# A change to a kernel

A Trainium2 kernel in Tile. Each change is traced through the code before it is run; then its result is given, and at the end why.

## The inputs

From the reference program:

~~~python
D_MODEL = 1024
BATCH = 1
SEQ = 512
DEPTH = 2
CHUNK = 64
Q_BLOCK = 128
N_A_LAYERS = DEPTH // 2
N_B_LAYERS = DEPTH - N_A_LAYERS
SSM_GROUP = 16
N_GROUPS = D_MODEL // SSM_GROUP
SSM_STATE = 64
HEAD_DIM = 64
N_HEADS = D_MODEL // HEAD_DIM
D_FF = 2816
CONV_W = 3
EPS = 1e-6
DT_MIN = 1e-3
DT_MAX = 1e-1
N_B_LAYERS_2 = DEPTH // 2
N_A_LAYERS_2 = DEPTH - N_B_LAYERS_2
SSM_EXPAND = 2
SSM_D_INNER = SSM_EXPAND * D_MODEL
SSM_HEAD_DIM = 64
SSM_HEADS = SSM_D_INNER // SSM_HEAD_DIM
SSM_GROUPS = 8
SSM_HEADS_PER_GROUP = SSM_HEADS // SSM_GROUPS
SSM_STATE_2 = 128
SSM_CONV = 4
SSM_CONV_DIM = SSM_D_INNER + 2 * SSM_GROUPS * SSM_STATE_2
SSM_IN_DIM = 2 * SSM_D_INNER + 2 * SSM_GROUPS * SSM_STATE_2 + SSM_HEADS
SSD_CHUNK = CHUNK
DIFF_HEAD_DIM = 64
DIFF_V_DIM = 2 * DIFF_HEAD_DIM
DIFF_HEADS = D_MODEL // DIFF_V_DIM
DIFF_WIDTH = DIFF_HEADS * DIFF_V_DIM
KV_DIM = DIFF_HEADS * 2 * DIFF_HEAD_DIM + DIFF_WIDTH
ALIBI_MAX_EXP = 8.0
EPS_2 = 1e-5
def setup_inputs(seed=0):
    out = dict(first_inputs(seed))
    for name, value in second_inputs(seed + 1).items():
        if name != "x":
            out[name + "_2"] = value
    return out
def setup_inputs(seed=0):
    import zlib
    import numpy as np
    out = dict(_drawn_inputs(seed))
    spreads = {}
    factors = {'a_norm': 4.833,
     'a_lam_re': 8.0,
     'kv_norm': 4.156,
     'k_norm': 8.0,
     'b_norm': 8.0,
     'b_q_norm': 8.0,
     'ffn_conv_b': 3.42,
     'a_conv_b_2': 6.801,
     'a_d_skip_2': 3.691,
     'kv_norm_g_2': 4.271,
     'b_norm_g_2': 4.195,
     'b_lambda_2': 8.0,
     'b_sub_g_2': 7.287}
    for name, (base, spread) in spreads.items():
        noise = np.random.default_rng([zlib.crc32(name.encode()), seed]).standard_normal(out[name].shape)
        drawn = base * np.exp(spread * noise) if base else spread * noise
        out[name] = __import__('jax').numpy.asarray(drawn.astype(out[name].dtype))
    for name, factor in factors.items():
        out[name] = (out[name] * factor).astype(out[name].dtype)
    return out
~~~

## The kernel

This version passes the check below. Parts that the changes do not touch are left out, as marked.

~~~python
import math
from contextlib import ExitStack
import numpy as np
import concourse.bass as bass
import concourse.tile as tile
from concourse import mybir
F32 = mybir.dt.float32
F32R = mybir.dt.float32r
BF16 = mybir.dt.bfloat16
I32 = mybir.dt.int32
AF = mybir.ActivationFunctionType
ALU = mybir.AluOpType
AX = mybir.AxisListType
PSUM = bass.MemoryType.PSUM
P = 128
T = 512
D = 1024
KD = D // P
# ... lines 19 to 21 left out
EPS2 = 1e-5
# ... lines 23 to 25 left out
def weave(main, side):
# ... lines 27 to 35 left out
    if main is not None:
        for _ in main:
            pass
def run(gen):
    for _ in gen:
        pass
class Net:
    def __init__(self, ctx, tc, a, out):
# ... lines 44 to 48 left out
        self.xp = pool("xs", 1)
        self.wraw = pool("wraw", 3)
        self.whl = pool("whl", 4)
        self.small = pool("small", 4)
# ... lines 53 to 59 left out
        self.slot, self.due = 0, {}
        self.pending = []
        self.h, self.xh, self.xl = [None] * 8, [None] * 8, [None] * 8
# ... lines 63 to 66 left out
    def consts(self):
        nc = self.nc
        c = self.load("cst", [P, P + 1])
        self.ident = c[:, 0:P]
        self.sgn = c[:, P : P + 1]
        self.ones = self.const.tile([P, P], F32, name="ones")
        nc.gpsimd.memset(self.ones, 1.0)
    def ps(self, name):
        return self.psp.tile([P, 512], F32, tag="ps", name=name)
    def wput(self, src, kk, n, gain=None, pool=False):
# ... lines 77 to 82 left out
        self.wseq.append(load)
# ... lines 84 to 88 left out
    def wgate(self):
        self.wseq.append(None)
# ... lines 91 to 102 left out
    def wfetch(self, into=None, eng=None):
        while len(self.wloads) < 2 and self.wpos < len(self.wseq):
# ... lines 105 to 109 left out
            self.wloads.append(self.wseq[self.wpos]())
            self.wpos += 1
        if self.wloads:
            self.wready.append(self.wloads.pop(0)(into, eng))
        return bool(self.wloads)
    def wget(self, n=1, ahead=3):
# ... lines 116 to 118 left out
        for _ in range(n):
# ... lines 120 to 124 left out
    def mm3(self, ps, pairs, first=True, last=True):
        nc = self.nc
        n = len(pairs)
        for i, (lh, ll, rh, rl) in enumerate(pairs):
            nc.tensor.matmul(ps, lh, rh, start=first and i == 0, stop=False)
            nc.tensor.matmul(ps, lh, rl, start=False, stop=False)
            nc.tensor.matmul(ps, ll, rh, start=False, stop=last and i == n - 1)
# ... lines 132 to 136 left out
    def at(self, n, f):
        self.due.setdefault(max(n, self.slot), []).append(f)
# ... lines 139 to 142 left out
    def g_tr(self, w, name, done, c0=0, xs=None, ps=None, ks=None, last=True):
# ... lines 144 to 147 left out
        xh, xl = xs or (self.xh, self.xl)
        for q in range(0, len(ks), 2):
            part = ks[q : q + 2]
            self.mm3(ps, [(w[k][0][:, c0 : c0 + P], w[k][1][:, c0 : c0 + P], xh[k], xl[k]) for k in part],
                     first and q == 0, last and q + 2 >= len(ks))
# ... lines 153 to 157 left out
    def g_nat(self, w, done, n=256, lag=0):
        tiles = []
        for i in range(4):
            tiles.append(self.ps(f"nat{i}")[:, 0:n])
            ts = slice(i * P, (i + 1) * P)
            self.mm3(tiles[i], [(self.xh[k][:, ts], self.xl[k][:, ts], *w[k]) for k in range(8)])
# ... lines 164 to 169 left out
    def tr_tile(self, w, name, c0=0, xs=None):
        r = []
        run(self.g_tr(w, name, r.append, c0, xs))
# ... lines 173 to 179 left out
    def out_tiles(self, pool, n):
        if n < 4:
            return (pool.tile([P, T], F32R, tag=f"oh{n}", name="oh"), pool.tile([P, T], F32R, tag=f"ol{n}", name="ol"))
        return (self.xp.tile([P, T], F32R, tag=f"xh{n}", name="oh"), self.xp.tile([P, T], F32R, tag=f"xl{n}", name="ol"))
# ... lines 184 to 188 left out
        xs = ([t[0] for t in outs[o : o + n]], [t[1] for t in outs[o : o + n]])
# ... lines 190 to 194 left out
    def g_out_early(self, outs, held, o=4, n=2):
        xs = ([t[0] for t in outs[o : o + n]], [t[1] for t in outs[o : o + n]])
        for q in range(2):
            w = self.wget(ahead=1)
            for r in range(2):
                ps = yield from self.g_tr(w, "po", None, r * P, xs, None, range(n), False)
                held.append((w, ps))
    def out_last(self, outs, held, post, o=4, n=2):
        xs = ([t[0] for t in outs[o : o + 4]], [t[1] for t in outs[o : o + 4]])
# ... lines 204 to 232 left out
    def rsqrt(self, m, n, tag, out=None):
        y = self.small.tile([P, n], F32, tag=f"rsy{n}", name=f"y_{tag}")
        t = self.small.tile([P, n], F32, tag=f"rst{n}", name=f"t_{tag}")
# ... lines 236 to 240 left out
    def square(self, j, perm=False, eng=None):
# ... lines 242 to 244 left out
        if j == 0:
            self.ssq = self.rp.tile([P, T], F32, tag="ssq", name="ssq")
            nc.scalar.activation(out=v(self.ssq), in_=h, func=AF.Square)
        else:
            sq = self.rp.tile([P, T], F32, tag=f"sq{j % 2}", name="sq")
            nc.scalar.activation(out=v(sq), in_=h, func=AF.Square)
            (eng or (nc.vector if j == 7 else nc.gpsimd)).tensor_tensor(out=self.ssq, in0=self.ssq, in1=sq, op=ALU.add)
    def split_x(self, j, gain=None, perm=False):
        nc = self.nc
        hi = self.xp.tile([P, T], F32R, tag=f"xh{j}", name=f"xh{j}")
        lo = self.xp.tile([P, T], F32R, tag=f"xl{j}", name=f"xl{j}")
        self.xh[j], self.xl[j] = hi, lo
# ... lines 257 to 263 left out
        else:
            g = gain[:, j : j + 1]
            nc.scalar.mul(out=hi, in_=h, mul=g)
            nc.vector.scalar_tensor_tensor(out=lo, in0=h, scalar=g, in1=hi.bitcast(F32),
                                           op0=ALU.mult, op1=ALU.subtract)
    def stats_rows(self, eps):
        nc = self.nc
        ps = self.ps("ps_ssq")
        for i in range(4):
            nc.tensor.matmul(ps[:, i : i + 1], self.ssq[:, i * P : (i + 1) * P], self.ones[:, 0:1],
                             start=True, stop=True)
        m = self.small.tile([P, 4], F32, tag="ms", name="ms")
        nc.vector.tensor_scalar(out=m, in0=ps[:, 0:4], scalar1=1.0 / D, scalar2=eps, op0=ALU.mult, op1=ALU.add)
        self.rsqrt(m, 4, "n", self.rn)
        nc.vector.tensor_scalar(out=self.rn2, in0=self.rn, scalar1=0.5, scalar2=None, op0=ALU.mult)
    def stats_bcast(self):
        nc = self.nc
        dg = self.rp.tile([P, 4, P], F32, tag="sq0", name="diag")
        nc.vector.tensor_tensor(out=dg, in0=self.ident.unsqueeze(1).to_broadcast([P, 4, P]),
                                in1=self.rn.unsqueeze(2).to_broadcast([P, 4, P]), op=ALU.mult)
        pb = self.ps("pb")
        nc.tensor.matmul(pb, self.ones, dg.rearrange("p i t -> p (i t)"), start=True, stop=True)
        nc.vector.tensor_copy(self.rb, pb)
    def stats(self, eps, bcast=True, skip=None):
        self.rn = self.small.tile([P, 4], F32, tag="rn", name="rn")
        self.rn2 = self.small.tile([P, 4], F32, tag="rn2", name="rn2")
        todo = [lambda: self.stats_rows(eps)]
        if bcast:
            self.rb = self.rp.tile([P, T], F32, tag="rb", name="rb")
            todo.append(self.stats_bcast)
# ... lines 294 to 307 left out
    def pair_inputs(self, pool, tmp, k, gain):
# ... lines 309 to 314 left out
        nc.scalar.mul(out=r, in_=x[:, R], mul=g0)
# ... lines 316 to 338 left out
    def ffn_body(self, i, gain, post, wk, ap, wc):
        nc, tc, at = self.nc, self.tc, self.at
# ... lines 341 to 346 left out
        parts = [[] for _ in range(6)]
        weights = [{} for _ in range(NF)]
# ... lines 349 to 353 left out
        def mul(e, o, x, y):
            e.tensor_tensor(out=o, in0=x, in1=y, op=ALU.mult)
# ... lines 356 to 394 left out
        def act(f, b, gp, scaled, val):
            gc = []
            def tap0():
                gc.append(wk.tile([P, T], F32, tag="gc", name="gc"))
# ... lines 399 to 404 left out
            def product():
                mul(v, gc[0], gc[0], self.rb)
                mul(v, gc[0], gc[0], val())
            def high():
                h_, l_ = (ap.tile([P, T], F32R, tag=t, name=t) for t in ("ah", "al"))
                parts[f // 4].append((h_, l_))
# ... lines 411 to 427 left out
        def pair(f):
# ... lines 429 to 442 left out
            act(f, b, lambda: gp, lambda: mul(v, gp[:, 2:], gp[:, 2:], self.rb), lambda: val)
# ... lines 444 to 454 left out
        x11, x21, x22 = ([(self.xh[k][:, c], self.xl[k][:, c]) for k in range(k0, k0 + 4)]
# ... lines 456 to 462 left out
        def scaled():
            first.append(padded())
            mul(v, first[0][:, 2:], pg, self.rb)
        act(0, base[0], lambda: first[0], scaled, lambda: pv)
        E = mybir.EngineType
        with tc.manual_schedule(engines={E.PE, E.DVE, E.Activation, E.Pool}):
            for f in range(1, NF):
                base.append(self.slot)
# ... lines 471 to 485 left out
        xs = tuple([t[r] for t in parts[5]] for r in range(2))
# ... lines 487 to 527 left out
    def s5_setup(self, wa, wk, par, start, mid):
# ... lines 529 to 546 left out
        c2 = float(np.float32(np.round((2 * math.pi - c1) * 2**23) / 2**23))
        c2 = float(np.uint32(np.float32(2 * math.pi - c1).view(np.uint32) & np.uint32(0xFFFFF000)).view(np.float32))
# ... lines 549 to 598 left out
        for x, n in ((er, "erh"), (ei, "eih")):
# ... lines 600 to 604 left out
            eh.append(y)
        er, ei = eh
        ph = []
        for n in range(8):
# ... lines 609 to 615 left out
            if n >= 2:
                ph.append((fr, fi))
# ... lines 618 to 656 left out
    def s5_u12(self, wk, b, t):
        t["u12"] = tuple(self.s5tmp.tile([P, 4, 8, 8], F32, tag=f"u{n}", name="u") for n in range(2))
        _, as_, bc_, bs = self.s5_phases(b)
# ... lines 660 to 674 left out
    def s5_phase(self, wk, b, t):
        ch = wk.tile([P, 2, 4, 8, 8], F32, tag="ch", name="ch")
        ac, _, bc_, bs = self.s5_phases(b)
# ... lines 678 to 690 left out
    def s5_turn(self, t):
# ... lines 692 to 694 left out
        for q in range(2):
            pt = self.ps("pt_v")
            for g in range(4):
                nc.tensor.transpose(pt[:, g * P : (g + 1) * P],
                                    vt[:, 4 * q + g].rearrange("p s h -> p (s h)"), self.ident)
# ... lines 700 to 710 left out
    def s5_lt(self, b, t):
# ... lines 712 to 715 left out
        nc.gpsimd.tensor_tensor(out=dd, in0=self.ident[0:16, 0:16].unsqueeze(1).to_broadcast([16, 8, 16]),
# ... lines 717 to 722 left out
    def s5_u(self, wk, b, t, n1):
# ... lines 724 to 726 left out
        for q in range(2):
            pu = self.ps("pu")
            for g in range(4):
                nc.tensor.transpose(pu[0:64, P * g : P * g + P],
                                    n1[:, 8 * (b % 4) + 4 * q + g].rearrange("c i h -> c (i h)"), self.ident)
# ... lines 732 to 734 left out
    def s5_swap(self, wk, src, name):
        nc = self.nc
        o = self.s5late.tile([P, 512], F32, tag="sw", name=name)
        for r in range(2):
            nc.scalar.mul(out=o[64 * r : 64 * r + 64], in_=src[64 - 64 * r : 128 - 64 * r], mul=1.0 - 2.0 * r)
# ... lines 740 to 768 left out
    def s5_y(self, t):
# ... lines 770 to 772 left out
        for q in range(2):
            py = self.ps("py")
            t["py"].append(py)
# ... lines 776 to 786 left out
    def s5_z(self, wk, b, t):
# ... lines 788 to 790 left out
        for s in range(8):
            nc.tensor.transpose(pz[:, 64 * s : 64 * s + 64], n2[:, s].rearrange("c g h -> c (g h)"),
                                self.ident[0:64, 0:64])
        t["ge"] = ge = self.s5late.tile([P, T], F32, tag="rr", name="ge")
        nc.scalar.activation(out=ge, in_=pz, func=AF.Gelu_apprx_tanh)
        hi = self.xp.tile([P, T], F32R, tag=f"xh{b}", name=f"gh{b}")
        lo = self.xp.tile([P, T], F32R, tag=f"xl{b}", name=f"gl{b}")
# ... lines 798 to 808 left out
    def s5(self, gain, post):
        nc, tc = self.nc, self.tc
        with tc.tile_pool(name="s5a", bufs=1) as wa, tc.tile_pool(name="s5n", bufs=2) as wn, \
                tc.tile_pool(name="s5b", bufs=2) as wk, tc.tile_pool(name="s5g", bufs=3) as self.s5big, \
                tc.tile_pool(name="s5t", bufs=1) as self.s5tmp:
            with tc.tile_pool(name="s5s", bufs=1) as ws:
# ... lines 815 to 821 left out
                def mid():
                    w = self.wget(2)
                    for i in range(4):
                        first.append(self.ps(f"nat{i}")[:, 0:256])
                        ts = slice(i * P, (i + 1) * P)
                        self.mm3(first[i], [(self.xh[k][:, ts], self.xl[k][:, ts], *w[k]) for k in range(8)])
                self.s5_setup(wa, ws, self.s5_par, start, mid)
            self.s5l = []
            for i in range(2):
                lt = wa.tile([P, 8, P], F32, name=f"lt{i}")
                nc.gpsimd.memset(lt, 0.0)
                self.s5l.append(lt)
            with tc.tile_pool(name="s5l", bufs=1) as self.s5late:
                self.s5_body(wk, wn, first, post)
    def s5_body(self, wk, wn, first, post):
# ... lines 837 to 839 left out
        def evac(c):
            return lambda i, ps: nc.scalar.mul(out=n1[c // 2][:, 16 * (c % 2) : 16 * (c % 2) + 16, i, :],
                                               in_=ps.rearrange("c (g h) -> c g h", g=16), mul=self.rn[:, i : i + 1])
        t = [{} for _ in range(10)]
        held = []
        def hold(into=None, eng=None):
            if not self.wready:
                self.wfetch(into, eng)
            held.append([self.wget(ahead=0), None, 0])
# ... lines 849 to 857 left out
        run(self.g_nat(self.wget(2), lambda i, ps: first.append(ps)))
# ... lines 859 to 971 left out
    def sb_heads(self, wk, nat, p, name, gain):
        nc = self.nc
        ps = self.ps(f"pt_{name}")
        for i in range(4):
            nc.tensor.transpose(ps[:, i * P : (i + 1) * P], nat[:, i, p * P : (p + 1) * P], self.ident)
        return self.stack(wk, name, lambda o, p: nc.scalar.mul(out=o, in_=ps[p], mul=gain[p]),
# ... lines 978 to 988 left out
    def sb_weights_of(self, wk, ps, segs):
# ... lines 990 to 996 left out
        for off, n in segs:
            nc.vector.tensor_tensor_scan(out=r[:, off : off + n][:, ::-1],
                                         data0=self.ones[:, 0:1].to_broadcast([P, n]),
# ... lines 1000 to 1004 left out
    def sb(self, gains, post):
# ... lines 1006 to 1008 left out
        with tc.tile_pool(name="sbk", bufs=1) as kp, tc.tile_pool(name="sbv", bufs=2) as vp, \
# ... lines 1010 to 1012 left out
            nc.gpsimd.tensor_copy(self.identb, self.ident)
# ... lines 1014 to 1016 left out
            gq8 = self.small.tile([P, 1], F32, tag="gq8", name="gq8")
# ... lines 1018 to 1020 left out
            def proj(u):
# ... lines 1022 to 1028 left out
                for nm in ("k", "q"):
                    x = un[nm] = kp.tile([P, 4, 256], F32, tag=f"{nm}n", name=f"{nm}n")
                    ss = self.small.tile([P, 16], F32, tag=f"ss_{nm}", name=f"ss_{nm}")
                    def evac(i, ps, x=x, ss=ss):
                        nc.scalar.mul(out=x[:, i], in_=ps, mul=self.rn[:, i : i + 1])
                        if i % 2:
                            while todo:
                                todo.pop(0)()
                            todo.append(self.head_square(op, x, ss, i // 2))
                    yield from steps(self.g_nat(self.wget(2), evac, lag=2 if u == 0 and nm == "k" else 0))
                    todo.append(lambda x=x, ss=ss, nm=nm: self.head_norm(x, ss, EPS1, nm))
                un["v"] = vv = vp.tile([P, 4, 4, 2, 64], F32R, tag="v", name="v")
                def evac(i, ps):
                    x = ps.rearrange("p (h d) -> p h d", h=4)
                    nc.scalar.mul(out=vv[:, i, :, 0], in_=x, mul=self.rn[:, i : i + 1])
                    nc.vector.scalar_tensor_tensor(out=vv[:, i, :, 1], in0=x, scalar=self.rn[:, i : i + 1],
# ... lines 1045 to 1056 left out
            def rows(u, p, hh, st):
# ... lines 1058 to 1064 left out
                w.append(t[:, P:])
                ps = self.ps("z3")
                self.sb_scores(ps, 0, q, k, hh, 3)
                w.append(self.sb_weights_of(wk, ps, ((0, 512),)))
            def turn(st):
                wT = st["wT"] = {}
                def tr(ps, off, hh, s):
                    for i in range(s, 4):
                        nc.tensor.transpose(ps[:, off + (i - s) * P : off + (i - s + 1) * P],
                                            st[hh][i][:, s * P : (s + 1) * P], self.ident)
                def fin(ps, nm, where):
                    h_ = (op if nm == "c" else wk).tile([P, 512], F32R, tag=f"wh{nm}", name="wh")
                    l_ = (op if nm == "c" else wk).tile([P, 512], F32R, tag=f"wl{nm}", name="wl")
                    nc.scalar.copy(h_, ps)
                    nc.vector.tensor_tensor(out=l_, in0=ps, in1=h_.bitcast(F32), op=ALU.subtract)
                    for hh, s, o in where:
                        n = (4 - s) * P
                        wT[hh, s] = (h_[:, o : o + n], l_[:, o : o + n])
                psc = self.ps("wtc")
                for hh in range(2):
                    ps = self.ps("wta")
                    tr(ps, 0, hh, 0)
                    fin(ps, "a", ((hh, 0, 0),))
                    ps = self.ps("wtb")
                    tr(ps, 0, hh, 1)
                    tr(ps, 3 * P, hh, 3)
                    fin(ps, "b", ((hh, 1, 0), (hh, 3, 3 * P)))
                    tr(psc, 256 * hh, hh, 2)
                fin(psc, "c", ((0, 2, 0), (1, 2, 256)))
            def values(u, p, st):
# ... lines 1095 to 1110 left out
                outs.append((oh, ol))
            def side():
                st = [{} for _ in range(8)]
                for n in range(9):
# ... lines 1115 to 1123 left out
                    if n > 0:
                        turn(st[n - 1])
# ... lines 1126 to 1171 left out
    def mamba(self, post):
        nc, tc = self.nc, self.tc
        v, g_ = nc.vector, nc.gpsimd
        with tc.tile_pool(name="mbc", bufs=1) as wc, tc.tile_pool(name="mbw", bufs=2) as wk, \
# ... lines 1176 to 1187 left out
            self.mm3(pd[0:32, :], [(*w[k], self.xh[k], self.xl[k]) for k in range(8)])
# ... lines 1189 to 1196 left out
            def decays_in():
                ps = self.ps("p_dtt")
                for i in range(4):
                    nc.tensor.transpose(ps[:, 32 * i : 32 * i + 32], dT[:, i * P : (i + 1) * P], self.ident[0:32, 0:32])
                z = wk.tile([P, 4, 32], F32, tag="at", name="dt_z")
                for i in range(4):
                    v.scalar_tensor_tensor(out=z[:, i], in0=ps[:, 32 * i : 32 * i + 32], scalar=self.rn[:, i : i + 1],
# ... lines 1204 to 1215 left out
            def decays_of():
                ps = self.ps("p_dec")
                for c in range(4):
                    for n, m in enumerate((tri[:, P:], triu, self.ones)):
# ... lines 1220 to 1225 left out
            def proj(g):
# ... lines 1227 to 1232 left out
                def evac_z(i, ps):
                    r2 = self.rn2[:, i : i + 1]
                    th = wk.tile([P, 256], F32, tag="zt", name="zt")
                    nc.scalar.activation(out=th, in_=ps, func=AF.Tanh, scale=r2)
                    nc.scalar.mul(out=sz[:, i], in_=ps, mul=r2)
# ... lines 1238 to 1240 left out
            def inside(g, c):
# ... lines 1242 to 1245 left out
                at = wk.tile([P, 2, 4, P], F32R, tag="at", name="at")
# ... lines 1247 to 1249 left out
                nc.tensor.transpose(pt[:, P : 2 * P], gr["xs0"][:, cs], self.ident)
                nc.tensor.transpose(pt[:, 2 * P : 3 * P], gr["xs1"][:, cs], self.ident)
                nc.tensor.transpose(pt[:, 0:P], bT[:, cs], self.ident)
# ... lines 1253 to 1274 left out
            def step(g, c):
# ... lines 1276 to 1278 left out
                if c == 0:
                    gr["u"] = wk.tile([P, 4, 256], F32, tag="u", name="u")
                    gr["ss"] = self.small.tile([P, 4], F32, tag="mbss", name="mbss")
# ... lines 1282 to 1312 left out
            def norm(g):
                gr = groups[g]
                ss, u = gr["ss"], gr["u"]
                v.tensor_scalar(out=ss, in0=ss, scalar1=1.0 / 256, scalar2=EPS2, op0=ALU.mult, op1=ALU.add)
                rs = self.rsqrt(ss, 4, "mb")
                for c in range(4):
                    nc.scalar.mul(out=u[:, c], in_=u[:, c], mul=rs[:, c : c + 1])
            def output(g):
                for r in range(2):
                    pt = self.ps("p_yT")
                    for c in range(4):
                        nc.tensor.transpose(pt[:, c * P : (c + 1) * P], groups[g]["u"][:, c, r * P : (r + 1) * P], self.ident)
                    n = 2 * g + r
                    gg = gng[:, n : n + 1]
                    pool, th, tl = (yp, f"yh{n % 8}", f"yl{n % 8}") if g < 6 else (self.xp, f"xh{n - 12}", f"xl{n - 12}")
                    h_ = pool.tile([P, T], F32R, tag=th, name="yh")
                    l_ = pool.tile([P, T], F32R, tag=tl, name="yl")
                    nc.scalar.mul(out=h_, in_=pt, mul=gg)
                    v.scalar_tensor_tensor(out=l_, in0=pt, scalar=gg, in1=h_.bitcast(F32), op0=ALU.mult, op1=ALU.subtract)
                    outs.append((h_, l_))
# ... lines 1333 to 1393 left out
    def diff(self, gains, post):
# ... lines 1395 to 1397 left out
        with tc.tile_pool(name="dfc", bufs=1) as wc, tc.tile_pool(name="dfk", bufs=2) as kp, \
# ... lines 1399 to 1416 left out
            def proj(u):
# ... lines 1418 to 1421 left out
                def g_heads(nm, scale):
                    def done(ps):
                        t = sp.tile([P, T], F32, tag="s", name="kq")
                        v.scalar_tensor_tensor(out=t, in0=ps, scalar=scale, in1=self.rb, op0=ALU.mult, op1=ALU.mult)
                        heads[nm].append(self.stack(kq, nm, lambda o, p: nc.scalar.copy(o, t[p]),
                                                    lambda o, p, h: g_.tensor_tensor(out=o, in0=t[p], in1=h.bitcast(F32),
                                                                                     op=ALU.subtract)))
                    for _ in range(2):
                        yield from self.g_tr(self.wget(), f"p_{nm}", done)
                def evac_v(i, ps):
                    x = ps.rearrange("p (h e) -> p h e", h=2)
                    nc.scalar.mul(out=vv[:, i, :, 0], in_=x, mul=self.rn[:, i : i + 1])
                    v.scalar_tensor_tensor(out=vv[:, i, :, 1], in0=x, scalar=self.rn[:, i : i + 1],
                                           in1=vv[:, i, :, 0].bitcast(F32), op0=ALU.mult, op1=ALU.subtract)
                def evac_g(i, ps):
                    th = sp.tile([P, 256], F32, tag="s", name="th")
                    nc.scalar.activation(out=th, in_=ps, func=AF.Tanh, scale=self.rn2[:, i : i + 1])
                    nc.scalar.mul(out=sg[:, i], in_=ps, mul=self.rn2[:, i : i + 1])
# ... lines 1440 to 1447 left out
            def scores(u, hl, st):
# ... lines 1449 to 1451 left out
                nc.scalar.mul(out=bias, in_=dist, mul=2.0 ** -(2 * u + hl + 1))
                st["rs"] = sm.tile([P, 4], F32, tag="rs", name="rs")
                st["w"] = [None] * 4
                for i in range(4):
# ... lines 1456 to 1459 left out
                    for r in range(2):
# ... lines 1461 to 1468 left out
                        es.append(s)
# ... lines 1470 to 1474 left out
                    v.reciprocal(out=iv, in_=sums)
                    cc = sm.tile([P, 1], F32, tag="cc", name="cc")
                    v.tensor_tensor(out=cc, in0=iv[:, 1:2], in1=nlam, op=ALU.mult)
                    v.tensor_tensor(out=cc, in0=cc, in1=sums[:, 0:1], op=ALU.mult)
                    v.tensor_copy(st["rs"][:, i : i + 1], iv[:, 0:1])
                    w = wc.tile([P, n], F32, tag=f"w{i}", name=f"w{i}")
                    v.scalar_tensor_tensor(out=w, in0=es[1][:, 0:n], scalar=cc, in1=es[0][:, 0:n],
                                           op0=ALU.mult, op1=ALU.add)
                    st["w"][i] = w
                    yield
            def weights(st):
                st["wT"] = wT = {}
                for nm, parts in (("a", ((0, 0),)), ("b", ((1, 0), (3, 3 * P))), ("c", ((2, 0),))):
                    ps = self.ps("wt")
                    tot = 0
                    for s, off in parts:
                        for i in range(s, 4):
                            nc.tensor.transpose(ps[:, off + (i - s) * P : off + (i - s + 1) * P],
                                                st["w"][i][:, s * P : (s + 1) * P], self.ident)
                        tot += (4 - s) * P
                    h_ = wc.tile([P, tot], F32R, tag=f"wh{nm}", name="wh")
                    l_ = wc.tile([P, tot], F32R, tag=f"wl{nm}", name="wl")
                    nc.scalar.copy(h_, ps[:, 0:tot])
                    v.tensor_tensor(out=l_, in0=ps[:, 0:tot], in1=h_.bitcast(F32), op=ALU.subtract)
                    for s, off in parts:
                        wT[s] = (h_[:, off : off + (4 - s) * P], l_[:, off : off + (4 - s) * P])
            def values(u, hl, st):
                _, vv, sg = units[u]
                cols = slice(hl * P, hl * P + P)
                st["on"] = on = wk.tile([P, 4, P], F32, tag="on", name="on")
                ss = sm.tile([P, 4], F32, tag="ss", name="ss")
                sq = wc.tile([P, P], F32, tag="sq", name="sq")
                rs = st["rs"]
                for i in range(4):
                    if i % 2 == 0:
                        po = self.ps("po")
                    o = po[:, i % 2 * 256 : i % 2 * 256 + 256]
                    for s in range(i + 1):
                        for r in range(2):
                            nc.tensor.matmul(o, st["wT"][s][r][:, (i - s) * P : (i - s + 1) * P],
                                             vv[:, s, hl].rearrange("p a e -> p (a e)"),
                                             start=(s, r) == (0, 0), stop=(s, r) == (i, 1))
                    nc.scalar.copy(on[:, i], o[:, 0:P])
                    v.tensor_tensor(out=on[:, i], in0=on[:, i], in1=o[:, P:], op=ALU.add)
                    nc.scalar.activation(out=sq, in_=on[:, i], func=AF.Square, scale=rs[:, i : i + 1],
                                         accum_out=ss[:, i : i + 1])
                v.tensor_scalar(out=ss, in0=ss, scalar1=1.0 / P, scalar2=EPS2, op0=ALU.mult, op1=ALU.add)
                y = self.rsqrt(ss, 4, "df")
                v.tensor_tensor(out=y, in0=y, in1=rs, op=ALU.mult)
                e = v if (u, hl) == (3, 1) else g_
                e.tensor_tensor(out=on, in0=on, in1=sg[:, :, cols], op=ALU.mult)
                e.tensor_tensor(out=on, in0=on, in1=y.unsqueeze(2).to_broadcast([P, 4, P]), op=ALU.mult)
            def output(u, hl, st):
                pt = self.ps("p_oT")
                for i in range(4):
                    nc.tensor.transpose(pt[:, i * P : (i + 1) * P], st["on"][:, i], self.ident)
                h_, l_ = self.out_tiles(wc, 2 * u + hl)
                nc.scalar.mul(out=h_, in_=pt, mul=gsub)
                v.scalar_tensor_tensor(out=l_, in0=pt, scalar=gsub, in1=h_.bitcast(F32), op0=ALU.mult, op1=ALU.subtract)
                outs.append((h_, l_))
            def side():
                st = [{} for _ in range(8)]
                for n in range(10):
                    sc = scores(n // 2, n % 2, st[n]) if n < 8 else iter(())
                    for i in range(4):
                        next(sc, None)
                        if i == 1 and 1 <= n < 9:
                            weights(st[n - 1])
                        if i == 3 and 1 <= n < 9:
                            values((n - 1) // 2, (n - 1) % 2, st[n - 1])
                        if i == 2 and n >= 2:
                            output((n - 2) // 2, n % 2, st[n - 2])
                        yield Net.SH[min(n, 6)]
            def main():
                for u in range(1, 4):
                    yield from proj(u)
                yield from self.g_out(outs)
                yield from self.g_out(outs, 4, 2)
            run(proj(0))
            weave(main(), side())
# ... lines 1555 to 1579 stand in the diff
    def pairs(w, n):
        return f(w.reshape(8, P, 2, n, P).transpose(3, 2, 1, 0, 4)).reshape(n, 2, P, 1024)
    def pair_tiles(w):
        return tiles(w, P).reshape(-1, 2, P, 1024)
    def tiles(w, c=256):
        k, n = w.shape[0] // P, w.shape[1] // c
        return f(w.reshape(k, P, n, c).transpose(2, 1, 0, 3)).reshape(n, P, k * c)
    def col(g):
        return f(g.reshape(-1, P).T)
    e = np.arange(P)
    r["cst"] = f(np.concatenate([np.eye(P), np.where(e < 64, 1.0, -1.0)[:, None]], 1).astype(np.float32))
    r["sb_mask"] = np.where(e[None, :] >= e[:, None], NEG, 0.0).astype(np.float32)
    r["mb_tri"] = np.concatenate([e[:, None] <= e[None, :], e[:, None] > e[None, :]], 1).astype(np.float32)
    s = np.arange(T)
    dist = -np.abs((384 + e)[:, None] - s[None, :]).astype(np.float32)
    r["df_dist"] = np.where((s // 64)[None, :] <= ((384 + e) // 64)[:, None], dist, -1.0e32).astype(np.float32)
    r["xT"] = f(i["x"][0].T)
    two = lambda w: np.concatenate([w, w], 0)
    r["s5_norm"] = col(i["a_norm"][0])
    r["s5_win"] = tiles(i["a_w_in"][0])
    r["s5_glu"] = pairs(i["a_w_glu"][0], 8)
    r["s5_par"] = f(np.concatenate([two(i["a_lam_re"][0].T), two(i["a_lam_im"][0].T),
                                    np.broadcast_to(i["a_log_dt"][0], (P, 64))], 1))
    r["s5_d"] = f(i["a_d"][0].reshape(64, 16).T)
    br, bi = (i[n][0].transpose(1, 0, 2) for n in ("a_b_re", "a_b_im"))
    cr, ci = (i[n][0].transpose(2, 0, 1) for n in ("a_c_re", "a_c_im"))
    bc = np.stack([np.concatenate(v, 0) for v in ((br, bi), (bi, br), (cr, ci), (ci, cr))], 1)
    r["s5_bc"] = f(bc.reshape(P, 4, 8, 8, 16).transpose(2, 0, 1, 3, 4))
    r["ffn_up"] = np.stack([pairs(w, NF) for w in i["ffn_w_up"]])
    def dn(w):
        out = []
        for k in range(0, NF, 4):
            kk = min(4, NF - k)
            x = w[k * P : (k + kk) * P].reshape(kk, P, kk, 1024 // kk).transpose(2, 1, 0, 3)
            out.append(f(x).reshape(kk, P, 1024))
        return np.concatenate(out)
    r["ffn_dn"] = np.stack([dn(w) for w in i["ffn_w_down"]])
    for l in range(2):
        r[f"ffn_norm{l}"] = col(i["ffn_norm"][l])
        r[f"ffn_cw{l}"] = f(i["ffn_conv_w"][l].reshape(3, NF, P).transpose(2, 1, 0))
        r[f"ffn_cb{l}"] = col(i["ffn_conv_b"][l])
    r["sb_wkv"] = tiles(i["w_kv"])
    r["sb_wq"] = tiles(i["b_w_q"][0])
    parts = lambda w: f(w.reshape(-1, 4, P, 4, 256).transpose(0, 3, 2, 1, 4)).reshape(-1, 4, P, 1024)
    pieces = lambda w: np.concatenate([parts(w[:512])[0], f(w[512:].reshape(2, 2, P, 2, 512).transpose(0, 3, 2, 1, 4))
                                       .reshape(4, P, 1024)])
    r["sb_wo"] = pieces(i["b_w_o"][0])
    r["sb_gains"] = f(np.concatenate([col(i["kv_norm"]), col(i["b_norm"][0]),
                                      two(i["k_norm"][:, None]), two(i["b_q_norm"][0][:, None])], 1))
    w = i["a_w_in_2"][0]
    r["mb_norm"] = col(i["a_norm_g_2"][0])
    r["mb_z"] = tiles(w[:, 0:2048])
    r["mb_x"] = pair_tiles(w[:, 2048:4096])
    r["mb_bc"] = pairs(w[:, 4096:6144], 8)
    r["mb_dt"] = tiles(w[:, 6144:6176], 32)
    cw = i["a_conv_w_2"][0].reshape(4, 32, P).transpose(2, 1, 0)
    r["mb_conv"] = f(np.concatenate([cw, i["a_conv_b_2"][0].reshape(32, P).T[:, :, None]], 2))
    r["mb_rows"] = f(np.concatenate([np.broadcast_to(i[n][0], (P, 32)) for n in ("a_dt_bias_2", "a_a_log_2", "a_d_skip_2")], 1))
    r["mb_gnorm"] = col(i["a_gate_norm_g_2"][0])
    r["mb_wout"] = parts(i["a_w_out_2"][0])
    for n, w in (("k", i["w_kv_2"]), ("q", i["b_w_in_2"][0])):
        r[f"df_w{n}"] = pair_tiles(w[:, :1024])
        r[f"df_w{'vg'[n == 'q']}"] = tiles(w[:, 1024:])
    r["df_gains"] = f(np.concatenate([col(i["kv_norm_g_2"]), col(i["b_norm_g_2"][0]), i["b_sub_g_2"][0][:, None],
                                      col(i["final_norm_g_2"])], 1))
# ... lines 1645 to 1651 stand in the diff
        g5 = n.load("s5_norm", [P, 8])
        n.s5_inputs()
        f0 = n.load("ffn_norm0", [P, 8])
        f1 = n.load("ffn_norm1", [P, 8])
        sg = n.load("sb_gains", [P, 18])
        mg = n.load("mb_norm", [P, 8])
        dg = n.load("df_gains", [P, 25])
        n.ffn_weights(0)
        n.sb_weights(sg)
        n.ffn_weights(1)
        n.mb_weights()
        n.df_weights(dg)
        n.s5(g5, n.post(f0))
        n.stats(EPS1, skip=2)
        n.ffn(0, f0, n.post(None))
        n.stats(EPS1, bcast=False, skip=1)
        n.sb(sg, n.post(f1))
        n.stats(EPS1, skip=2)
        n.ffn(1, f1, n.post(mg))
        n.stats(EPS2, skip=0)
        n.mamba(n.post(None))
        n.stats(EPS2, skip=1)
        n.diff(dg, n.post_last(dg))
        n.final()
def kernel(**inputs):
    import concourse.bacc as bacc
    from concourse.bass_utils import run_bass_kernel_spmd
    arrays = prep({k: np.asarray(v) for k, v in inputs.items()})
    nc = bacc.Bacc("TRN2", target_bir_lowering=False, num_devices=1)
    a = {k: nc.dram_tensor(f"in_{k}", v.shape, mybir.dt.from_np(v.dtype), kind="ExternalInput").ap()
         for k, v in arrays.items()}
    out = nc.dram_tensor("out_0", _OUT, F32, kind="ExternalOutput").ap()
# ... lines 1684 to 1687 stand in the diff
~~~

## The check

Each version is built for the chip and then run in the instruction-level simulator with its race detector on. The run must end, and the outputs must be finite and agree with the reference within bounds. A version can fail by a data race, a semaphore race, a deadlock, NaN or inf, wrong values, a read of memory that it has not written, or a refusal by the build. The simulator fills memory that was never written with NaN and refuses most reads of bytes that still belong to an earlier tile. Tile gives a tile its slot at its first write; tiles of one tag take their slots in the order in which the code first writes them, while other ready work may be reordered; a deadlock over slots is found when the kernel is built.

## Change 1, to the kernel above

~~~diff
--- before.py
+++ after.py
@@ -1555,25 +1555,43 @@
             self.table("natural_log_exp_and_others")
             run(self.g_out(outs, 6, 2, post))
     def post_last(self, gains):
+        self.turned = []
+        def turn(j):
+            if j % 4 == 0:
+                self.turned.append([self.ps("fin") for _ in range(4)])
+            for i in range(4):
+                self.nc.tensor.transpose(self.turned[j // 4][i][:, j % 4 * P : j % 4 * P + P],
+                                         self.xh[j][:, i * P : (i + 1) * P], self.ident)
         def f(j):
             self.square(j, eng=self.nc.vector)
             self.xh[j] = self.xp.tile([P, T], F32, tag=f"xl{j}", name="fin")
             self.nc.scalar.mul(out=self.xh[j], in_=self.h[j], mul=gains[:, 17 + j : 18 + j])
+            if j >= 2:
+                turn(j - 2)
+            if j == 7:
+                self.last = lambda: [turn(n) for n in (6, 7)]
         return f
     def final(self):
         nc = self.nc
         v = nc.vector
         ps = self.ps("ps_fin")
-        nc.tensor.matmul(ps, self.ones, self.ssq, start=True, stop=True)
-        m, y, t = (self.xp.tile([P, T], F32, tag=f"xh{i}", name="fin") for i in range(3))
-        v.tensor_scalar(out=m, in0=ps, scalar1=1.0 / D, scalar2=EPS2, op0=ALU.mult, op1=ALU.add)
+        for i in range(4):
+            nc.tensor.matmul(ps[:, i : i + 1], self.ssq[:, i * P : (i + 1) * P], self.ones[:, 0:1],
+                             start=True, stop=True)
+        m, y, t = (self.small.tile([P, 4], F32, tag=n, name=n) for n in ("ms", "rn", "rn2"))
+        v.tensor_scalar(out=m, in0=ps[:, 0:4], scalar1=1.0 / D, scalar2=EPS2, op0=ALU.mult, op1=ALU.add)
         nc.scalar.activation(out=y, in_=m, func=AF.Ln)
         nc.scalar.activation(out=y, in_=y, func=AF.Exp, scale=-0.5)
         self.newton(y, t, m, y)
-        for j in range(8):
-            e = nc.gpsimd if j in (2, 5) else v
-            e.tensor_tensor(out=self.xh[j], in0=self.xh[j], in1=y, op=ALU.mult)
-            nc.sync.dma_start(out=self.out[j * P : (j + 1) * P, :], in_=self.xh[j])
+        self.last()
+        for n in range(2):
+            for i in range(4):
+                o = self.xp.tile([P, T], F32, tag=f"xh{4 * n + i}", name="o")
+                if i % 2:
+                    nc.scalar.mul(out=o, in_=self.turned[n][i], mul=y[:, i : i + 1])
+                else:
+                    v.tensor_scalar(out=o, in0=self.turned[n][i], scalar1=y[:, i : i + 1], scalar2=None, op0=ALU.mult)
+                nc.sync.dma_start(out=self.out[i * P : (i + 1) * P, n * 512 : n * 512 + 512], in_=o)
 def prep(i):
     f = np.ascontiguousarray
     r = {}
@@ -1645,7 +1663,7 @@
     r["df_lam"] = f(np.broadcast_to(i["b_lambda_2"][0].reshape(1, 256), (P, 256)))
     r["df_wout"] = pieces(i["b_w_out_2"][0])
     return {k: np.ascontiguousarray(v) for k, v in r.items()}
-_OUT = (D, T)
+_OUT = (T, D)
 def build(tc, a, out):
     with ExitStack() as ctx:
         n = Net(ctx, tc, a, out)
@@ -1684,4 +1702,4 @@
     with tile.TileContext(nc) as tc:
         build(tc, a, out)
     r = run_bass_kernel_spmd(nc, [{f"in_{k}": v for k, v in arrays.items()}], core_ids=[0])
-    return np.ascontiguousarray(r.results[0]["out_0"].T)[None]
+    return np.ascontiguousarray(r.results[0]["out_0"])[None]
~~~

### Trace

**Step 1. The diff in order.**
- `post_last` gains `self.turned` and `turn(j)`. That function takes four tiles by `self.ps("fin")` at j % 4 == 0 and writes four [P, P] transposes of `self.xh[j]`, at column j % 4 * P of each tile.
- `f(j)` calls `turn(j - 2)` from j = 2. At j = 7 it sets `self.last`, which will do turns 6 and 7.
- `final` replaces one all-ones matmul by four one-column matmuls into `ps_fin`. `m, y, t` become [P, 4] tiles of pool `small`, under tags "ms", "rn" and "rn2".
- `final` then calls `self.last()` and runs an evacuation loop with tiles `o` of tags `xh0` to `xh7`, vector and scalar reads of `turned`, and DMAs to `self.out` blocks of [128, 512].
- `_OUT` becomes (T, D) and the host-side `.T` is dropped.

**Step 2. How many PSUM tiles does `turn` take, and when?** The line is `self.turned.append([self.ps("fin") for _ in range(4)])`, and `ps` is `self.psp.tile([P, 512], F32, tag="ps", name=name)`. A tile is 512 × 4 = 2048 bytes per partition, which is one full bank.
- f(0) and f(1): no turn.
- f(2): turn(0) appends `turned[0]`, four tiles. The loop over i writes all four at columns 0:128, so all four take slots here.
- f(3), f(4), f(5): turns 1, 2, 3 write columns 128:256, 256:384 and 384:512 of the same four tiles.
- f(6): turn(4) appends `turned[1]`, four more tiles, and writes each of them at columns 0:128.
- f(7): turn(5) writes columns 128:256 and `self.last` is set.

After f(6), eight tiles of tag "ps" have been written under the name "fin".

**Step 3. Is any of those eight read before `final`'s loop?** The only readers in print are `mul=y[:, i : i + 1]` on `in_=self.turned[n][i]` and the `tensor_scalar` with `in0=self.turned[n][i]`, both in the last loop of `final`. A tile's release depends on all of its accessors, so none of the eight slots comes free before those reads complete. `turned[1]` also still awaits the writes of turns 6 and 7.

**Step 4. Where does `ps_fin` get a slot?** The Trainium skill's PSUM page gives eight banks of 2 KiB per partition, and one tile here fills one. The `bufs` of `psp` is in a line left out, but no PSUM pool can offer more than eight such slots. In `final`, `ps = self.ps("ps_fin")` is first written by `nc.tensor.matmul(ps[:, i : i + 1], ...)`. In code order that is after every call of `f`, so after turn(4). It is at least the ninth tile of the tag needed at once. Its slot must come from a "fin" tile.

Following the chain:
- `ps_fin` must be written before `v.tensor_scalar(out=m, in0=ps[:, 0:4], ...)`;
- `m` feeds the Ln, the Exp and `newton`, which give `y`;
- `y` is the scalar operand of every read of `turned[n][i]`;
- only those reads release a "fin" slot, and `ps_fin` needs one.

That is a closed cycle.

**Step 5. Can reordering get around it?** Tiles of one tag are first written in the order of the code, so `ps_fin` cannot be written ahead of `turned[1]`. Could `f` be called in an order that leaves turn(4) out? The order of the calls lies in `g_out`, which is left out, but turn(4) belongs to f(6), and `self.last` runs only turns 6 and 7. All eight values of j are needed for `square` and for `self.xh`, so f(6) runs before `final` whatever the order. With fewer than eight slots in `psp` the stall would come sooner, at the first writes of `turned[1]`. The finding does not depend on the hidden number.

**Step 6. Could the block happen still earlier?** After `weave`, the last line of `diff` is `run(self.g_out(outs, 6, 2, post))`. The "po" tile for j = 7 also has tag "ps". If its first matmul comes after turn(4) in the code, all eight slots are already held and it waits too. f(7) needs that tile's result, and `final` needs `ssq` from f(7). Whether `g_out` writes it before or after f(6) is not printed. Either case ends in the same kind of failure.

**Step 7. Are the transposes legal?** `self.xh[j]` is an F32 [P, T] tile, `self.ident` is F32 [P, P], and the output is F32 in PSUM. The slice `self.xh[j][:, i * P : (i + 1) * P]` runs to 512 at i = 3. Token block i lands in tile i and feature block j at column j % 4 * P. The layout is right and the operands are legal.

**Step 8. Do the four one-column groups in `ps_fin` disturb each other?** Each has `start=True, stop=True`, so each overwrites its own column and nothing accumulates across them. The first_mm flag clears bits and not data, as the PSUM page says. Column i, partition p receives the sum of squares of token 128·i + p, which matches `y[:, i : i + 1]` on tile i. This part holds.

**Step 9. Tags and the output.** `o` uses `xh{4 * n + i}`. `out_tiles` used `xh4` to `xh7` for the late outs, and their last reads are `g_out` matmuls, which come earlier. The "fin" SBUF tiles sit under `xl{j}`, so `o` does not collide with them. The DMA targets rows 128·i and columns 512·n of a (512, 1024) output, which fits `_OUT` and the dropped `.T`. The vector and scalar engines may read PSUM. `newton` is left out; its new operands are all [P, 4].

**Step 10. Weighing.** The arithmetic, shapes and layout stand. The slot cycle of step 4 stands on every schedule: eight full-bank tiles held until `y` exists, and `y` needing a ninth. Values never get a chance to be compared, since the scheduler meets the slot cycle when the kernel is built. The forecast is a deadlock over PSUM slots, found at the build.

Verdict before the run: it deadlocks (chance of passing: 3 in 100).

### Result

The version deadlocked.

~~~text
DeadlockException: Deadlock detected!
Tile po_22292 (needed by I-22293, InstMatmult from kernel.py::129) is waiting for a slot of tag 'ps' of pool 'ps' (bufs=8); all of that tag's slots are held by fin_22212, fin_22213, fin_22214, fin_22215, fin_22284, fin_22285, fin_22286, fin_22287.
Tile fin_22282 (needed by I-22283, InstActivation from kernel.py::1568) is waiting for a slot of tag 'xl6' of pool 'xs' (bufs=1); all of that tag's slots are held by ol_21992.
If the tiles on a line above must be live at the same time, raise bufs= for their tag or give some of them another tag.
  line 1702, in kernel: with tile.TileContext(nc) as tc:
~~~

## Trying a fix

Step 6 found this block: fin_22212 to fin_22215 and fin_22284 to fin_22287 hold all 8 slots while po_22292 waits; the xl6 wait on ol_21992 likely follows from it. Step 4's ps_fin comes next. Turns 4 and 5 must wait until ps_fin is written.

~~~diff
--- before.py
+++ after.py
@@ -1567,8 +1567,8 @@
             self.xh[j] = self.xp.tile([P, T], F32, tag=f"xl{j}", name="fin")
             self.nc.scalar.mul(out=self.xh[j], in_=self.h[j], mul=gains[:, 17 + j : 18 + j])
-            if j >= 2:
+            if 2 <= j < 6:
                 turn(j - 2)
             if j == 7:
-                self.last = lambda: [turn(n) for n in (6, 7)]
+                self.last = lambda: [turn(n) for n in range(4, 8)]
         return f
     def final(self):
~~~

Before `final` only turned[0] holds slots, leaving four for the po tiles. Then ps_fin makes five, and the second group asks for four more: nine in all. The ninth waits only for the read of ps_fin into `m`, which needs no later tile, so no cycle remains. The xl6 wait should end once po_22292's matmuls run. Remaining risks are a hidden fault in `newton`, the reused SBUF tags or the new output layout. Chance of passing: 88 in 100.

The patched version passed the check.

The run confirms that both waits are gone and that `newton` and the [T, D] output pass the check; the patched version was not run on a chip. The patch cures the fault by moving turns 4 and 5 out of `f` into `final`, where they come after the last projections in the code. "Turns 4 and 5 must wait" holds only while `turned[0]` keeps its four banks until `y` exists; copying `turned[0]` out unscaled after turn 3 would free them and is another possible mend, which was not run. Copying only `turned[1]` out would not help, because it is complete only after turn 7, which needs the last po tile.

## Why change 1 failed

The rule is that a PSUM slot frees only after all of a tile's accessors, so tiles whose reads need `y` may not fill the tag while a tile that leads to `y` is unwritten. Before the change the blocks waited for `y` in SBUF, under `xl{j}`, and no "fin" tile held a PSUM slot.

On a chip. The build stops while the instructions are being ordered, so no program exists and nothing reaches a chip.

The trace in hindsight. Steps 2 to 4 gave the count that decided it, and they hold. The ninth tile that the message names is a po tile, not `ps_fin`; step 6 had raised that case and left it open because `g_out` is not printed. The result settles it: the blocked po matmul comes after `turn(4)`. Step 4's closure for `ps_fin` would still hold had the projections finished; that was not run. Step 9 compared `o` with the "fin" tiles but did not examine the wait of an `xl6` "fin" tile on an earlier `ol`, the message's second blocked tile. The patched version passed with that tag unchanged.

To carry over. When a change keeps PSUM tiles live until a late value is known, count them against the tag's slots, and check every tile that must still be written under that tag to compute that value, here the last projection and then `ps_fin`.
